# A change to a kernel

A Trainium2 kernel in Tile. Each change is traced through the code before it is run; then its result is given, and at the end why.

## The inputs

From the reference program:

~~~python
D_MODEL = 2048
BATCH = 1
SEQ = 256
DEPTH = 1
CHUNK = 64
H_A = 8
DK_A = 128
DV_A = 128
D_A = H_A * DK_A
H_B = 8
DH_B = 128
D_B = H_B * DH_B
N_PAST_CHUNKS = 8
BAND = N_PAST_CHUNKS + 1
REL_FUTURE = CHUNK - 1
REL_PAST = 2 * CHUNK - 1
N_REL = REL_FUTURE + REL_PAST + 1
D_FF = -(-8 * D_MODEL // (3 * 256)) * 256
N_IN = 4 * D_A + 3 * D_B + 2 * D_MODEL
EPS = 1e-6
HEAD_DIM = 128
MIX_WIDTH = D_MODEL
NSA_HEADS = MIX_WIDTH // 2 // HEAD_DIM
NSA_KV_GROUPS = 2
NSA_HPG = NSA_HEADS // NSA_KV_GROUPS
MOBA_HEADS = MIX_WIDTH // 2 // HEAD_DIM
CMP_LEN = 32
CMP_STRIDE = 16
CMP_HIDDEN = HEAD_DIM
SEL_LEN = 64
SEL_TOPK = 16
WINDOW = 512
MOBA_BLOCK = 256
MOBA_TOPK = 3
D_FF_2 = 4 * D_MODEL
ROPE_THETA = 10000.0
NSA_Q_CHUNK = 64
MOBA_Q_CHUNK = 16
NSA_Q_W = NSA_HEADS * HEAD_DIM
NSA_KV_W = NSA_KV_GROUPS * HEAD_DIM
NSA_GATE_W = 3 * NSA_HEADS
MOBA_W = MOBA_HEADS * HEAD_DIM
IN_WIDTHS = (NSA_Q_W,) + (NSA_KV_W,) * 6 + (NSA_GATE_W, MOBA_W, MOBA_W, MOBA_W)
def setup_inputs(seed=0):
    out = dict(first_inputs(seed))
    for name, value in second_inputs(seed + 1).items():
        if name != "x":
            out[name + "_2"] = value
    return out
def setup_inputs(seed=0):
    import zlib
    import numpy as np
    out = dict(_drawn_inputs(seed))
    spreads = {}
    factors = {'b_gate': 8.0,
     'norm_mix': 5.456,
     'norm_ffn': 15.317,
     'hgrn_lb_logits': 2.867,
     'hgrn_out_gain': 7.875,
     'q_gain': 8.0,
     'k_gain': 8.0,
     'rel_bias': 22.733,
     'b_ada_2': 12.529,
     'pre_norm_mix_2': 47.143,
     'post_norm_mix_2': 200.0,
     'cmp_k_pos_2': 64.0,
     'cmp_v_pos_2': 165.602,
     'pre_norm_ffn_2': 200.0,
     'post_norm_ffn_2': 200.0,
     'cmp_k_w1_2': 4.017,
     'cmp_k_w2_2': 4.114,
     'cmp_v_w1_2': 3.511,
     'cmp_v_w2_2': 2.873}
    for name, (base, spread) in spreads.items():
        noise = np.random.default_rng([zlib.crc32(name.encode()), seed]).standard_normal(out[name].shape)
        drawn = base * np.exp(spread * noise) if base else spread * noise
        out[name] = __import__('jax').numpy.asarray(drawn.astype(out[name].dtype))
    for name, factor in factors.items():
        out[name] = (out[name] * factor).astype(out[name].dtype)
    return out
~~~

## The kernel

This version passes the check below. Parts that the changes do not touch are left out, as marked.

~~~python
from contextlib import ExitStack
import numpy as np
import concourse.bacc as bacc
import concourse.bass as bass
from concourse import mybir
from concourse.bass_utils import run_bass_kernel_spmd
from concourse.tile import TileContext
F32 = mybir.dt.float32
F32R = mybir.dt.float32r
U8 = mybir.dt.uint8
AF = mybir.ActivationFunctionType
OP = mybir.AluOpType
# ... lines 13 to 36 left out
def shape_constants():
# ... lines 38 to 66 left out
    for m in LEVELS:
        r = t % (2 * m)
        masks.append(((r < m)[:, None] & (r >= m)[None, :] & ((t // (2 * m))[:, None] == (t // (2 * m))[None, :])))
    masks.append(np.eye(128, dtype=bool))
# ... lines 71 to 78 left out
class Task:
    def __init__(self, gen, prio, kind):
        self.gen, self.prio, self.kind, self.ready = gen, prio, kind, 0.0
class Prog:
# ... lines 83 to 85 left out
    MARGIN = 0.2
    SLACK = {-2: 99.0, -1: 99.0, 0: 4.0, 1: 3.0, 2: 3.5}
    def __init__(self, tc, ins, out, dbg=None, stop=99):
# ... lines 89 to 92 left out
        self.cur = 0.0
# ... lines 94 to 108 left out
    def slot(self, t, pool, tag, bufs):
        k = (id(pool), tag)
        self.turn[k] = n = self.turn.get(k, -1) + 1
        self.place[t.tensor.name if hasattr(t, "tensor") else t.name] = (k, n % bufs)
    def spans(self, ap):
        name = ap.tensor.name
        lo = hi = ap.offset
        for st, n in list(ap.ap)[1:]:
            if st < 0:
                lo += st * (n - 1)
            else:
                hi += st * (n - 1)
        p = self.place.get(name, name)
        return [(p, i) for i in range(lo // 128, hi // 128 + 1)]
# ... lines 123 to 132 left out
    def op(self, eng, dur, outs, ins):
# ... lines 134 to 158 left out
        self.cur = max(self.cur, done + self.LAT)
        if self.log is not None:
            self.log[eng].append((t, end, outs[0].tensor.name, ins))
# ... lines 162 to 173 left out
    def act(self, out, in_, func=AF.Copy, tset=None, **kw):
        want = tset or SETS.get(func)
        if want and want != self.set:
            self.nc.scalar.preload_act_table_set(want)
            self.set = want
            self.clk["at"] += 1.3
        extra = [v for v in kw.values() if not isinstance(v, (int, float))]
        acc = [kw["accum_out"]] if "accum_out" in kw else []
        fixed = (0.051 if self.in_psum(in_) else 0.094) + 0.093 * len(extra)
        self.op("at", self.width(in_) / 1200.0 + fixed, [out] + acc, [in_] + extra)
        self.nc.scalar.activation(out=out, in_=in_, func=func, **kw)
    @staticmethod
    def in_psum(ap):
        return ap.tensor.name[0] in "asd" and ap.tensor.name.split("_")[0] in ("acc", "s0", "s1", "s2", "d0")
# ... lines 188 to 190 left out
    def tt(self, out, a, b, op):
        self.vec(out, (a, b))
        self.nc.vector.tensor_tensor(out=out, in0=a, in1=b, op=op)
# ... lines 194 to 196 left out
    def ts(self, out, a, s1, op0, s2=None, op1=None):
        self.vec(out, (a,), 960.0 if self.in_psum(a) else 1920.0, (s1, s2))
        kw = {"op1": op1} if op1 is not None else {}
        self.nc.vector.tensor_scalar(out=out, in0=a, scalar1=s1, scalar2=s2, op0=op0, **kw)
# ... lines 201 to 219 left out
        self.nc.vector.copy_predicated(out, mask, data)
    def mm(self, out, lhsT, rhs, start=True, stop=True):
        n = self.width(out)
        if lhsT.dtype == F32R:
            c = max(n + 6, 257 if n > 128 else 511)
        else:
            c = max(4 * n + 12, 1022 if n < 96 and self.width(lhsT) > 64 else 500)
        self.op("pe", c / 2400.0, [out], [lhsT, rhs])
        self.nc.tensor.matmul(out, lhsT, rhs, start=start, stop=stop)
    def tr(self, out, in_):
        p = in_.shape[0]
        self.op("pe", 0.11, [out], [in_, self.ident])
        self.nc.tensor.transpose(out, in_, self.ident[:p, :p])
    def dma(self, out, in_):
        n = self.width(out) * out.shape[0] * 4
        ks = self.spans(out)
        t = max(self.clk["sp"], self.now, self.ready_at([in_], "sp"))
        for k in ks:
            for d in (self.wr, self.rd):
                t = max(t, d.get(k, (0.0,))[0] + self.LAT)
        self.clk["sp"] = t + 0.475
        t = max(self.clk["dma"], t + 1.1)
        self.clk["dma"] = end = t + n / 360e3
        for k in ks:
            self.wr[k] = (end + 1.5, "dma")
        self.cur = max(self.cur, end + 1.5)
        if self.log is not None:
            self.log["dma"].append((t, end, out.tensor.name, [in_]))
        self.nc.sync.dma_start(out=out, in_=in_)
    def spawn(self, gen, prio=1, kind=None):
        t = Task(gen, prio, kind)
        t.ready = self.cur
        self.queue.append(t)
    def admit(self):
        for t in list(self.queue):
            lim = self.limits.get(t.kind)
            if lim is not None and sum(x.kind == t.kind for x in self.tasks) >= lim:
                continue
            self.queue.remove(t)
            self.tasks.append(t)
    def run(self, t):
        self.cur = 0.0
        try:
            r = next(t.gen)
        except StopIteration:
            self.tasks.remove(t)
            return True
        if r == "wait":
            return False
# ... lines 269 to 275 stand in the diff
    def poll(self):
        for h in list(self.hooks):
            if h[0]():
                self.hooks.remove(h)
                h[1]()
    def pump(self, force=False):
        ran = False
        while True:
            self.poll()
            self.admit()
            moved = False
            for t in sorted(self.tasks, key=lambda t: t.prio):
                slack = self.SLACK[t.prio]
                if not force and (t.ready > self.pe or max(self.at, self.dv) > self.pe + slack):
                    continue
                if self.run(t):
                    moved = ran = True
            if not moved or force:
                return ran
    def stall(self):
        if not self.pump():
            due = [t.ready for t in self.tasks if t.ready > self.pe]
            eng = max(self.at, self.dv)
            nxt = min(due) if due else self.pe + 0.3
            self.now = min(max(nxt, self.pe + 0.1), max(eng, nxt))
            self.stalls += 1
            if self.stalls > 20000:
                raise RuntimeError(f"stuck: {[(t.kind, t.ready) for t in self.tasks]} {[t.kind for t in self.queue]} p={self.p}")
    def get(self, kind="s"):
        while True:
            if not self.free[kind]:
                yield "wait"
                continue
            i = min(self.free[kind], key=lambda i: self.busy((id(self.psum), f"{kind}{i}"), 0))
            late = self.busy((id(self.psum), f"{kind}{i}"), 0) - self.pe
            if late <= 0.05:
                break
            yield late
        self.free[kind].remove(i)
        shape = [128, 512] if kind == "s" else [128, 2, 512]
        self.uid += 1
        t = self.psum.tile(shape, F32, tag=f"{kind}{i}", name=f"{kind}{i}_{self.uid}", bufs=1)
        self.slot(t, self.psum, f"{kind}{i}", 1)
        return t, (kind, i)
    def rel(self, k):
        self.free[k[0]].append(k[1])
    def raw_get(self):
        i = self.raw_free.pop(0)
        self.uid += 1
        return self.tile(self.rawp, [128, 1024], f"raw{i}"), i
    def add_groups(self, groups):
        for g in groups:
            for i, kc in enumerate(g.chunks):
                if i % 2 == 0:
                    self.pairs.append((g, i))
                self.items.append((g, i, kc, len(self.pairs) - 1, i % 2))
# ... lines 332 to 347 left out
    def split_ahead(self):
        while self.next_pair < len(self.pairs):
            pi = self.next_pair
            la = 2 if any(t.prio < 0 for t in self.tasks) else self.LA
# ... lines 352 to 364 left out
            if pool == "h":
                h, l = (a[:, 1, 8 * j:8 * j + 8].rearrange("p a b -> p (a b)").rearrange("p (j n) -> p j n", j=2)
                        for a in (self.hh, self.hl))
# ... lines 368 to 370 left out
            for a, b, c in self.halves(pi, h, l, src):
                self.act(a, c)
                self.tt(b, c, a.bitcast(F32), OP.subtract)
            self.ring[pi] = (h, l, slot)
            self.raw_free.append(s)
# ... lines 376 to 380 left out
    def add_ring(self, pool, n):
        for j in range(n):
            self.ring_free.append((pool, j))
# ... lines 384 to 388 left out
    def emit(self, tb):
# ... lines 390 to 393 left out
        ps = g.acc[tb][:, :g.n]
        h, l, slot = self.ring[pi]
# ... lines 396 to 401 left out
        if tb == 1 and w == 1:
            del self.ring[pi]
            self.ring_free.append(slot)
        if last:
            self.cur = 0.0
            g.evac(tb, ps)
    def main(self, until):
# ... lines 409 to 413 left out
        while self.p[1] < until:
# ... lines 415 to 437 left out
            due = [t.ready for t in self.tasks if t.ready > self.pe]
# ... lines 439 to 452 left out
        h, l, slot = self.ring[pi]
# ... lines 454 to 459 left out
    def split_rows(self, ps, hi, lo, scale=None):
        kw = {} if scale is None else {"scale": scale}
        self.act(hi, ps, AF.Copy, **kw)
        if scale is None:
            self.tt(lo, ps, hi.bitcast(F32), OP.subtract)
        else:
            self.stt(lo, ps, scale, hi.bitcast(F32), OP.mult, OP.subtract)
    def rstd_of(self, r, ss, n):
        for _ in self.rstd_steps(r, ss, n):
            pass
    def rstd_steps(self, r, ss, n):
        self.ts(ss, ss, -0.5 / n, OP.mult, -0.5 * EPS, OP.add)
        yield
        self.act(r, ss, AF.Ln, scale=-2.0)
        self.act(r, r, AF.Exp, scale=-0.5)
        yield
        if self.width(r) == 1:
            self.stt(ss, r, r, ss, OP.mult, OP.mult)
        else:
            self.tt(ss, ss, r, OP.mult)
            self.tt(ss, ss, r, OP.mult)
        self.stt(r, ss, 1.5, r, OP.add, OP.mult)
    def row_rstd(self, tb, r, ss):
        ss = ss[:, 4 * tb:4 * tb + 4]
        self.sum4(ss)
        for _ in self.rstd_steps(r, ss[:, 0:1], D):
            if tb:
                yield
    def tile(self, pool, shape, tag, bufs=1, dtype=F32):
        self.uid += 1
        t = pool.tile(list(shape), dtype, tag=tag, name=f"{tag}_{self.uid}", bufs=bufs)
        self.slot(t, pool, tag, bufs)
        return t
    def pool(self, name, side):
        self.uid += 1
        g = self.tc.tile_pool(name=f"{name}{self.uid}", bufs=1, side=side, reuse_waits="tile")
# ... lines 496 to 504 left out
    def build(self):
# ... lines 506 to 514 left out
        base = es.enter_context(tc.tile_pool(name="base", bufs=1, side="left"))
        self.base = base
        self.rawp = es.enter_context(tc.tile_pool(name="rawp", bufs=1, side="left"))
        ringp = es.enter_context(tc.tile_pool(name="ringp", bufs=1, side="left"))
        self.psum = es.enter_context(tc.tile_pool(name="psum", bufs=1, space=PSUM))
# ... lines 520 to 531 left out
    def phase1(self):
# ... lines 533 to 554 left out
        def xsplit(k):
# ... lines 556 to 558 left out
            self.stt(xl[:, k], v[:, k % 4], g, xh[:, k].bitcast(F32), OP.mult, OP.subtract)
# ... lines 560 to 567 left out
        def setup():
            for k in range(1, 16):
# ... lines 570 to 573 left out
                if k % 4 == 3:
                    self.raw_free.append(xs[k // 4][1])
# ... lines 576 to 581 left out
            self.tt(m, self.col("lb0", 0, 8), self.col("lb1", 0, 8), OP.max)
            self.tt(e0, self.col("lb0", 0, 8), m, OP.subtract)
            self.tt(e1, self.col("lb1", 0, 8), m, OP.subtract)
            self.act(e0, e0, AF.Exp)
            self.act(e1, e1, AF.Exp)
            self.tt(m, e0, e1, OP.add)
            self.recip(m, m)
            self.tt(self.lb, e0, m, OP.mult)
            self.ts(self.lb, self.lb, 2.0 ** -63, OP.max)
            self.ts(self.omlb, self.lb, -1.0, OP.mult, 1.0, OP.add)
            self.tt(gqk, self.col("q_gain"), self.col("k_gain"), OP.mult)
            self.ts(gqk, gqk, SCALE, OP.mult)
            yield
            yield from self.lb_rows(hgp, 0)
            sq = self.stat[:, 4:8]
            for tb in range(2):
# ... lines 598 to 603 left out
                for i, (t, s) in enumerate(two):
                    self.act(t, t, AF.Square, accum_out=sq[:, 2 * i + tb:2 * i + tb + 1])
                    self.raw_free.append(s)
            self.raw_keep = 1
            yield
            self.tt(sq[:, 0:2], sq[:, 0:2], sq[:, 2:4], OP.add)
            self.rstd_of(rstd, sq[:, 0:2], D)
            self.done.add("rs")
            self.act(self.cs, self.col("c", 0, 16), AF.Sigmoid)
            self.tt(self.cs, self.cs, self.col("c", 0, 16), OP.mult)
            for dst, src, o, n in ((lmat[:, 0:576], ins["cst"], 128, 576), (lmat[:, 576:1152], ins["cst"], 704, 576),
# ... lines 615 to 621 left out
                self.raw_free.append(s)
# ... lines 623 to 631 left out
        self.spawn(setup(), 0)
# ... lines 633 to 640 left out
        def G(c0, evac, **kw):
            groups.append(Group(w, q16, c0, 512, lhs, evac, **kw))
# ... lines 643 to 661 left out
        P = {}
        def open2():
# ... lines 664 to 671 left out
            self.spawn(self.gemv(P["gm"]), 2, "gemv")
# ... lines 673 to 689 left out
        def ev_pa(j):
            def ev(tb, ps):
                t = gate[0, tb]
                self.tt(t, ps, t, OP.mult)
            return ev
        def ev_pb(j):
            def ev(tb, ps):
                m, t = gate[0, tb], gate[1, tb]
                self.tt(t, ps, t, OP.mult)
                self.tt(m, m, t, OP.add)
                self.spawn(self.to_split(m, P["mh"], P["ml"], 4 * j, tb, ("m", j, tb)), 0)
# ... lines 701 to 706 left out
        for j in range(4):
            groups.append(Group(w, q16, 7168 + 512 * j, 512, lhs, ev_gate(0, j), pre=open2 if j == 0 else None))
            groups.append(Group(w, q16, 9216 + 512 * j, 512, lhs, ev_gate(1, j)))
            groups.append(Group("w_proj_a", [0, 1], 512 * j, 512, lhs_y(0), ev_pa(j), need=lambda tb, k: ("hgd", k)))
            groups.append(Group("w_proj_b", [0, 1], 512 * j, 512, lhs_y(8), ev_pb(j), need=lambda tb, k: ("atd", k)))
# ... lines 712 to 716 left out
        def open3():
# ... lines 718 to 722 left out
            self.hh = self.tile(P["h"], [128, 2, 16, 128], "hh", dtype=F32R)
            self.hl = self.tile(P["h"], [128, 2, 16, 128], "hl", dtype=F32R)
# ... lines 725 to 728 left out
        ss, rs = self.stat[:, 48:56], self.stat[:, 56:58]
        def post3(tb, j):
            sl = self.xr[:, tb, 512 * j:512 * (j + 1)]
            ps, k = yield from self.get()
# ... lines 733 to 735 left out
            self.act(jk, sl, AF.Square, accum_out=ss[:, 4 * tb + j:4 * tb + j + 1])
# ... lines 737 to 740 left out
            self.tt(j4, p4, gain, OP.mult)
            self.split_rows(j4, self.hh[:, tb, 4 * j:4 * j + 4], self.hl[:, tb, 4 * j:4 * j + 4])
            self.rel(k)
            self.done.add(("h1", j, tb))
            if j == 3:
                self.sum4(ss[:, 4 * tb:4 * tb + 4])
                self.rstd_of(rs[:, tb:tb + 1], ss[:, 4 * tb:4 * tb + 1], D)
                self.done.add(("rs2", tb))
        def ev3(j):
            def ev(tb, ps):
# ... lines 751 to 753 left out
                self.tt(sl, ps, sl, OP.add)
                self.spawn(post3(tb, j), 0)
            return ev
        self.add_groups([Group("w_out", q16, 512 * j, 512, lhs_m, ev3(j), lag=4,
                               need=lambda tb, k: ("m", k // 4, tb)) for j in range(4)])
        end3 = len(self.items)
        if self.stop <= 3:
            self.main(len(self.items))
            self.finish_tasks()
            self.dump("x1", self.xr)
            for n in ("close_e", "close_m", "close_gm", "close_h", "close_x"):
                P[n]()
            return
        NEXT = 2
        def open4():
            P["close_e"]()
            P["close_m"]()
            P["f"], P["close_f"] = self.pool("ffn", "left")
            P["fh"] = self.tile(P["f"], [128, 24, T], "fh", dtype=F32R)
            P["fl"] = self.tile(P["f"], [128, 24, T], "fl", dtype=F32R)
            P["ext"], P["close_ext"] = self.pool("ext", "right")
            self.add_ring(P["ext"], NEXT)
            self.done.add("p4")
        self.hook(lambda: self.p[1] >= end3 and ("rs2", 0) in self.done and ("rs2", 1) in self.done, open4)
        def lhs_h(tb, k):
            return self.hh[:, tb, k], self.hl[:, tb, k]
        def ev_fg(j):
            def ev(tb, ps):
                while "p4" not in self.done:
                    self.stall()
                r = rs[:, tb:tb + 1]
                sg = self.tile(P["f"], [128, 512], "fs", 2)
                self.act(sg, ps, AF.Sigmoid, scale=r)
                g = self.tile(P["f"], [128, 512], f"fg{tb}")
                gate["f", tb] = g
                self.stt(g, ps, r, sg, OP.mult, OP.mult)
            return ev
        def ev_fu(j, part, jl):
            def ev(tb, ps):
                hd = self.tile(P["f"], [128, 512], "fs", 2)
                self.stt(hd, ps, rs[:, tb:tb + 1], gate["f", tb], OP.mult, OP.mult)
                self.spawn(self.to_split(hd, P["fh"], P["fl"], 4 * jl, tb, ("hid", j, tb)), 0)
            return ev
        def ev5(j, last):
            def ev(tb, ps):
                sl = self.xr[:, tb, 512 * j:512 * (j + 1)]
                self.tt(sl, ps, sl, OP.add)
                if last:
# ... lines 802 to 809 stand in the diff
            for j in range(j0, j1):
                for half, ev in ((0, ev_fg(j)), (1, ev_fu(j, part, j - j0))):
                    groups.append(Group("w_ffn_in", q16, half * DFF + 512 * j, 512, lhs_h, ev, lag=4,
                                        need=(lambda tb, k: ("h1", k // 4, tb)) if part == 0 and j == 0 else None))
            def lhs_f(tb, k, o=4 * j0):
                sl = slice(tb * 128, (tb + 1) * 128)
                return P["fh"][:, k - o, sl], P["fl"][:, k - o, sl]
            for j in range(4):
                groups.append(Group("w_ffn_out", range(j0, j1), 512 * j, 512, lhs_f, ev5(j, part == 1),
                                    lag=LAG5 if part and j > 1 else 4, need=lambda tb, k: ("hid", k // 4, tb)))
        self.add_groups(groups)
        end5 = len(self.items)
        self.hook(lambda: self.p[1] >= end5 - 4 * 20, lambda: self.lend_h(end5))
        self.P = P
        if self.stop <= 5:
            self.main(len(self.items))
            self.finish_tasks()
            self.dump("x2", self.xr)
            self.dump("mod", self.modc)
            self.dump("h2", self.hh.bitcast(F32))
            for n in ("close_f", "close_gm", "close_ext", "close_h", "close_x"):
                P[n]()
            return
        self.phase6(end5, NEXT)
    def phase6(self, end5, NEXT):
        nc, ins, P = self.nc, self.ins, self.P
        w = "w_in_2"
        q16 = [0, 1, 2, 3]
        ss = self.stat[:, 48:56]
        def lhs_h(tb, k):
            return self.hh[:, tb, k], self.hl[:, tb, k]
        def open6():
            P["close_f"]()
            P["close_gm"]()
            P["o"], P["close_o"] = self.pool("ot", "left")
            P["r"], P["close_r"] = self.pool("rope", "left")
            P["n"], P["close_n"] = self.pool("nsa", "left")
            self.oh = self.tile(P["o"], [128, 16, T], "oh", dtype=F32R)
            self.ol = self.tile(P["o"], [128, 16, T], "ol", dtype=F32R)
            r, n = P["r"], P["n"]
            self.rc = self.tile(r, [128, 4, 128], "rc")
            self.tri = self.tile(r, [128, 256], "tri")
            self.cm = self.tile(n, [128, 2, 16], "cm")
            o = 128 + 9 * 128
            self.dma(self.tri, ins["cst"][:, o:o + 256])
            self.dma(self.cm, ins["cst"][:, o + 256:o + 288].rearrange("p (b n) -> p b n", b=2))
            self.dma(self.rc, ins["cst"][:, o + 288:o + 800].rearrange("p (b n) -> p b n", b=4))
            self.kT = self.tile(n, [128, 2, 528], "kT")
# ... lines 858 to 868 left out
        self.hook(lambda: self.p[1] >= end5 and ("h2", 3, 1) in self.done and "gemv" in self.done, open6)
        def wait(*keys):
            while not all(k in self.done for k in keys):
                self.stall()
        def rope(tb, ps, nh):
# ... lines 874 to 880 left out
            t3 = t[:, :n].rearrange("p (h d) -> p h d", h=nh)
            u3 = u[:, :n].rearrange("p (h two d) -> p h two d", h=nh, two=2)
            p3 = type(ps)(ps.tensor, ps.offset, [list(ps.ap[0]), [128, nh], [1, 128]])
            self.tt(t3, p3, cos, OP.mult)
            self.tt(u3, swap, sin, OP.mult)
            self.tt(t[:, :n], t[:, :n], u[:, :n], OP.add)
            return t
        def heads_t(t, nh, dst, key, use_act=True):
            ps, k = yield from self.get()
# ... lines 890 to 894 left out
            self.done.add(key)
        def ev_ks(kind):
            def ev(tb, ps):
# ... lines 898 to 902 left out
                self.spawn(heads_t(t, 2, self.kT[:, :, o:o + 128], ("nk", kind, tb)), 0)
# ... lines 904 to 908 left out
        def ev_kc(tb, ps):
# ... lines 910 to 912 left out
            self.spawn(heads_t(t, 4, self.cx[:, :, tb * 128:(tb + 1) * 128], ("cx", tb)), 0)
            self.raw_keep = 1
            if tb == 1:
                self.spawn(self.compress(), 0)
        def ev_qn(s):
            def ev(tb, ps):
                t = rope(tb, ps, 4)
                self.spawn(heads_t(t, 4, self.qT[:, 4 * s:4 * s + 4, tb * 128:(tb + 1) * 128], ("nq", s, tb)), 0)
                if tb == 1:
                    for j in range(4):
                        self.spawn(self.nsa_head(4 * s + j), 1, "ns")
            return ev
        self.ms = {}
        def ev_m(s, what):
            def ev(tb, ps):
# ... lines 928 to 934 left out
                if what == "v":
                    self.act(dst[:, tb], ps)
                    if tb == 1:
                        for j in range(4):
                            self.spawn(self.moba_head(s, j), 1, "mo")
                else:
                    t = rope(tb, ps, 4)
                    self.spawn(heads_t(t, 4, dst[:, :, tb * 128:(tb + 1) * 128], ("m" + what, s, tb)), 0)
# ... lines 943 to 955 left out
        def need(tb, k):
            return ("h2", k // 4, tb)
# ... lines 958 to 965 left out
        for s in range(2):
            for i, what in enumerate("qkv"):
                groups.append(Group(w, q16, 2584 + 1024 * i + 512 * s, 512, lhs_h, ev_m(s, what)))
# ... lines 969 to 973 left out
            self.dump("ol", self.ol.bitcast(F32))
            for n in ("close_n", "close_r", "close_o", "close_mo", "close_h", "close_x"):
                P[n]()
            return
        def open7():
            P["close_n"]()
            P["g"], P["close_g"] = self.pool("g7", "left")
            self.og = self.tile(P["g"], [128, 2, D], "og")
            self.gg = self.tile(P["g"], [128, D], "gg")
            self.spawn(self.gate_rows(2, self.gg, "gg2"), 0)
        def ns_done():
            return all(("nsd", h) in self.done for h in range(8))
        def open_ext():
            P["close_mo"]()
            P["ext"], P["close_ext"] = self.pool("ext", "right")
            self.add_ring(P["ext"], NEXT)
        self.hook(ns_done, open7)
        self.hook(lambda: "mop" in self.done and all(("mod_", h) in self.done for h in range(8)), open_ext)
        def lhs_o(tb, k):
            sl = slice(tb * 128, (tb + 1) * 128)
            return self.oh[:, k, sl], self.ol[:, k, sl]
        s2 = self.stat[:, 0:8]
        def sums7(tb, j, ps):
            jk = self.tile(P["g"], [128, 512], "gt", 2)
            self.act(jk, ps, AF.Square, accum_out=ss[:, 4 * tb + j:4 * tb + j + 1])
            js = slice(512 * j, 512 * (j + 1))
            self.tt(self.og[:, tb, js], ps, self.gg[:, js], OP.mult)
        def ev7(j):
            def ev(tb, ps):
                wait("gg2")
                if j < 3:
                    sums7(tb, j, ps)
                else:
                    self.spawn(post7(tb, ps), tb - 2)
            return ev
        def post7(tb, ps):
            yield
            sums7(tb, 3, ps)
            if tb:
                yield
            r = self.stat[:, 60 + tb:61 + tb]
            yield from self.row_rstd(tb, r, ss)
            bufs = []
            for j in range(4):
                js = slice(512 * j, 512 * (j + 1))
                x = self.xr[:, tb, js]
                self.stt(x, self.og[:, tb, js], r, x, OP.mult, OP.add)
                if tb:
# ... lines 1022 to 1028 stand in the diff
                         for j in range(4)])
        end7 = len(self.items)
        self.hook(lambda: self.p[1] >= end7 - 4 * 16, lambda: self.lend_h(end7))
        def open8():
            P["close_g"]()
            P["close_r"]()
            P["close_o"]()
            P["u"], P["close_u"] = self.pool("ffn2", "left")
            P["uh"] = self.tile(P["u"], [128, 16, T], "uh", dtype=F32R)
            P["ul"] = self.tile(P["u"], [128, 16, T], "ul", dtype=F32R)
            self.fa = self.tile(P["u"], [128, 2, D], "fa")
            self.gg = self.tile(P["u"], [128, D], "gg")
            self.spawn(self.gate_rows(5, self.gg, "gg5"), 1)
            self.done.add("p8")
        self.hook(lambda: self.p[1] >= end7 and ("h3", 3, 0) in self.done and ("h3", 3, 1) in self.done, open8)
        def ev8(qd, j):
            def ev(tb, ps):
                wait("p8")
                t = self.tile(P["u"], [128, 512], "ut", 3)
                self.act(t, ps, AF.Relu)
                self.act(t, t, AF.Square)
                self.spawn(self.to_split(t, P["uh"], P["ul"], 4 * j, tb, ("u", qd, j, tb)), 0)
            return ev
        def ev9(qd, j):
            def ev(tb, ps):
                js = slice(512 * j, 512 * (j + 1))
                f = self.fa[:, tb, js]
                if qd == 0:
                    self.act(f, ps)
                    return
                self.tt(f, ps, f, OP.add)
                if qd == 3:
                    self.spawn(post9(tb, j), 0)
            return ev
        def post9(tb, j):
            js = slice(512 * j, 512 * (j + 1))
            f = self.fa[:, tb, js]
            jk = self.tile(P["u"], [128, 512], "ut", 3)
            self.act(jk, f, AF.Square, accum_out=ss[:, 4 * tb + j:4 * tb + j + 1])
            yield
            self.tt(f, f, self.gg[:, js], OP.mult)
            if j < 3:
                return
            r = self.stat[:, 60 + tb:61 + tb]
            self.sum4(ss[:, 4 * tb:4 * tb + 4])
            self.rstd_of(r, ss[:, 4 * tb:4 * tb + 1], D)
            for i in range(4):
                sl = slice(512 * i, 512 * (i + 1))
# ... lines 1077 to 1081 left out
        for qd in range(4):
            for j in range(4):
                groups.append(Group("w_up", q16, 2048 * qd + 512 * j, 512, lhs_h, ev8(qd, j), lag=LAG8 if qd == 0 and j < 2 else 4,
                                    need=(lambda tb, k: ("h3", k // 4, tb)) if qd == 0 and j == 0 else None))
# ... lines 1086 to 1088 left out
            for j in range(4):
                groups.append(Group("w_down", range(4 * qd, 4 * qd + 4), 512 * j, 512, lhs_u, ev9(qd, j),
# ... lines 1091 to 1097 left out
    def gate_rows(self, piece, dst, key):
        for j in range(4):
            ps, k = yield from self.get()
            for c in range(4):
                o = 16 * piece + 4 * j + c
# ... lines 1103 to 1106 left out
        self.done.add(key)
    def compress(self):
        P = self.P
        while not (("cx", 0) in self.done and ("cx", 1) in self.done):
            yield "wait"
        for kv in range(2):
            blk = self.tile(P["c"], [128, 32, 30], "blk", 1)
            pos = self.cpos[:, kv, :, None].to_broadcast([128, 32, 15])
            for g in range(2):
                x = self.cx[:, 2 * kv + g]
                win = type(x)(x.tensor, x.offset, [list(x.ap[0]), [1, 32], [16, 15]])
                self.tt(blk[:, :, 15 * g:15 * g + 15], win, pos, OP.add)
            ps, k = yield from self.get()
            for part in range(4):
# ... lines 1121 to 1130 left out
                self.raw_free.append(s)
# ... lines 1132 to 1134 left out
            self.tt(sb[:30], ps[:30, :128], sb[:30], OP.mult)
            self.rel(k)
            yield
            ps, k = yield from self.get()
# ... lines 1139 to 1143 left out
            ps, k = yield from self.get()
# ... lines 1145 to 1157 left out
    def nsa_head(self, h):
        P = self.P
        g = h // 4
        keys = ["cmp"] + [("nq", g, tb) for tb in range(2)] + [("nk", i, tb) for i in range(2) for tb in range(2)] + [
            ("ng", 0), ("ng", 1)]
        while not all(k in self.done for k in keys):
# ... lines 1164 to 1168 left out
        ps, k = yield from self.get()
        self.mm(ps[:, :272], q[:, 0:128], kT[:, 0:272])
        d, kd = yield from self.get("d")
# ... lines 1172 to 1196 left out
        for tb in range(2):
            o = 12 + 3 * tb
            self.tt(sm[:, o:o + 3], sm[:, o:o + 3], self.ng[:, tb, 3 * h:3 * h + 3], OP.mult)
        for i in range(6):
            sl = S[:, cuts[i]:cuts[i + 1]]
            self.ts(sl, sl, sm[:, 12 + i:13 + i], OP.mult)
        yield
        d, kd = yield from self.get("d")
        for b, offs in ((0, (16, 288, 416, 0)), (1, (144, 544, 672, 272))):
            for i in range(3):
                self.tr(d[:, b, i * 128:(i + 1) * 128], S[:, offs[i]:offs[i] + 128])
            self.tr(d[:16, b, 384:512], S[:, offs[3]:offs[3] + 16])
        yield
        PT = self.tile(n, [128, 2, 384], "nPT", 2)
        PcT = self.tile(n, [16, 2, 128], "nPc", 2)
        self.act(PT, d[:, :, 0:384])
        self.vcopy(PcT, d[:16, :, 384:512])
        self.rel(kd)
        yield
        ps, k = yield from self.get()
        gs = slice(g * 128, (g + 1) * 128)
        for b in range(2):
            self.mm(ps[:, 0:256], self.vs[:, b, 0, gs], PT[:, b, 0:256], b == 0, False)
            self.mm(ps[:, 128:256], self.vs[:, b, 1, gs], PT[:, b, 256:384], False, False)
        self.mm(ps[:, 0:256], self.vc[:, gs], PcT.rearrange("p b t -> p (b t)"), False, True)
        yield
        self.split_rows(ps[:, :T], self.oh[:, h], self.ol[:, h])
        self.rel(k)
        self.done.add(("nsd", h))
    def moba_head(self, s, j):
        while not all(("m" + c, s, tb) in self.done for c in "qk" for tb in range(2)):
            yield "wait"
        h = 4 * s + j
        yield from self.softmax_head(self.P["mo"], "m", self.ms[s, "q"][:, j], self.ms[s, "k"][:, j],
                                     self.tri[:, 128:], self.tri, SCALE, self.ms[s, "v"], j,
                                     self.oh[:, 8 + h], self.ol[:, 8 + h])
        self.done.add(("mod_", h))
    def sum4(self, s):
        self.vec(s[:, 0:1], (s,))
        self.nc.vector.tensor_reduce(out=s[:, 0:1], in_=s, axis=AX.X, op=OP.add)
    def square(self, sl, acc, pool, tag, key):
        yield
        jk = self.tile(pool, [128, 512], tag, 2)
        self.act(jk, sl, AF.Square, accum_out=acc)
        self.done.add(key)
    def to_split(self, src, hi, lo, c0, tb, key):
        ps, k = yield from self.get()
        for c in range(4):
            self.tr(ps[:, c * 128:(c + 1) * 128], src[:, c * 128:(c + 1) * 128])
        yield
        sl = slice(tb * 128, (tb + 1) * 128)
        p4 = ps.rearrange("p (c t) -> p c t", c=4)
# ... lines 1249 to 1255 stand in the diff
            yield "wait"
# ... lines 1257 to 1264 stand in the diff
        self.ts(t, self.xr[:, tb, 512 * j:512 * (j + 1)], r, OP.mult)
        yield
# ... lines 1267 to 1289 stand in the diff
            c0, j = self.gq[n]
            t = self.tile(pool, [128, 2, 512], "graw", 2)
            self.dma(t, self.block("w_ada", 256 * j, c0, 512))
            self.gt[n] = self.wr[self.spans(t)[0]][0]
            self.gtile[n] = t
        return True
    def gemv(self, pool):
        nc = self.nc
        acc = self.tile(pool, [128, 512], "gacc")
        start = self.pe
        n = 0
        self.gq = [(2048 * piece + 512 * blk, j) for piece in (0, 1, 3, 4, 2, 5) for blk in range(4) for j in range(8)]
        self.gt, self.gtile = {}, {}
        for piece in (0, 1, 3, 4, 2, 5):
            for blk in range(4):
                for j in range(8):
                    if n >= len(self.gq):
                        raise RuntimeError
                    while self.pe < start + n * self.gemv_pace or not self.gload(n, pool):
                        yield "wait"
                    self.gload(n + 1, pool)
                    while self.pe < self.gt[n]:
                        yield "wait"
                    t = self.gtile.pop(n)
                    n += 1
                    for i in range(2):
                        c = self.cs[:, 2 * j + i:2 * j + i + 1]
                        if i + j == 0:
                            self.ts(acc, t[:, i], c, OP.mult)
                        else:
                            self.stt(acc, t[:, i], c, acc, OP.mult, OP.add)
                    if j < 7:
                        yield 0.0
                yield
                ps, k = yield from self.get()
                for c in range(4):
                    self.tr(ps[:, c * 128:(c + 1) * 128], acc[:, c * 128:(c + 1) * 128])
                yield
                o = 16 * piece + 4 * blk
                self.vec(self.modc[:, o:o + 4], (ps,), 960.0 / 128)
                nc.vector.tensor_reduce(
                    out=self.modc[:, o:o + 4], in_=ps.rearrange("p (c t) -> p c t", c=4), axis=AX.X, op=OP.add)
                self.rel(k)
            m = self.modc[:, 16 * piece:16 * piece + 16]
            self.tt(m, m, self.col("b_ada", 16 * piece, 16), OP.add)
            gain = self.col({0: "pre_mix", 2: "post_mix", 3: "pre_ffn", 5: "post_ffn"}[piece // 3 * 3 + (0 if piece % 3 == 1 else 2)], 0, 16)
            if piece % 3 == 1:
                self.stt(m, m, 1.0, gain, OP.add, OP.mult)
            elif piece % 3 == 2:
                self.tt(m, m, gain, OP.mult)
            self.done.add(("mod", piece))
        self.done.add("gemv")
    def wait_for(self, key):
        def f():
            while key not in self.done:
# ... lines 1345 to 1350 left out
    def lb_rows(self, hgp, s):
        ps, k = yield from self.get()
# ... lines 1353 to 1369 left out
    def to_kq(self, src, S, w, tb, s):
        ps, k = yield from self.get()
# ... lines 1372 to 1377 left out
    def ev_f(self, hgp, s):
        def ev(tb, ps):
# ... lines 1380 to 1388 left out
            self.tt(sg, sg, oml, OP.mult)
            self.tt(sg, sg, lbr, OP.add)
# ... lines 1391 to 1393 left out
            self.tt(S["ll"][:, tb], sg, S["lh"][:, tb].bitcast(F32), OP.subtract)
            self.spawn(self.to_kq(kk, S, 0, tb, s), 0)
        return ev
    def spawn_now(self, gen):
        self.spawn(gen, 0)
        self.pump()
    def ev_q(self, hgp, s):
        def ev(tb, ps):
# ... lines 1402 to 1407 left out
            self.spawn(self.to_kq(kk, S, 1, tb, s), 0)
        return ev
    def ev_g(self, hgp, s, lmat, masks):
        def ev(tb, ps):
# ... lines 1412 to 1416 left out
            if tb == 1:
                for j in range(4):
                    self.spawn(self.hgrn_head(hgp, S, s, j, lmat, masks), 1, "hg")
        return ev
    def ev_i(self, hgp, s):
        def ev(tb, ps):
# ... lines 1423 to 1428 left out
            else:
                self.act(S["v"][:, tb], ps)
                self.spawn(self.late_scale(S["v"], s, tb), 1)
# ... lines 1432 to 1438 left out
    def hgrn_head(self, hgp, S, s, j, lmat, masks):
# ... lines 1440 to 1447 left out
        ps, k = yield from self.get()
        for tb in range(2):
# ... lines 1450 to 1455 left out
        for half in range(2):
            ex = self.tile(hgp, [128, 4, T], "ex", 2)
            for tb in range(2):
                ps, k = yield from self.get()
# ... lines 1460 to 1473 left out
            for i, m in enumerate(lv):
# ... lines 1475 to 1477 left out
                self.tt(e, e, sel, OP.mult)
                if i % 2 == 1:
                    yield
            for i in range(0, 4, 2):
                ps, k = yield from self.get()
# ... lines 1483 to 1502 left out
        ps, k = yield from self.get()
# ... lines 1504 to 1508 left out
        ss = self.tile(hgp, [128, 4], "ss", 2)
        for tb in range(2):
            self.act(y[:, tb], ps[:, tb * 128:(tb + 1) * 128], AF.Square, accum_out=ss[:, tb:tb + 1])
        self.rstd_of(ss[:, 2:4], ss[:, 0:2], 128)
        yield
        for tb in range(2):
            self.stt(y[:, tb], ps[:, tb * 128:(tb + 1) * 128], ss[:, 2 + tb:3 + tb], S["g"][:, tb, hs], OP.mult, OP.mult)
        self.rel(k)
        yield
        ps, k = yield from self.get()
        for tb in range(2):
            self.tr(ps[:, tb * 128:(tb + 1) * 128], y[:, tb])
        yield
        self.split_rows(ps[:, :T], self.x1["yh"][:, h], self.x1["yl"][:, h], self.col("out_gain", h))
# ... lines 1523 to 1530 left out
    def ev_qk(self, atp, s, w):
        def ev(tb, ps):
# ... lines 1533 to 1537 left out
            ss = self.tile(atp, [128, 8], "ass", 2)
            self.act(t, ps, AF.Copy, scale=self.rstd1[:, tb:tb + 1])
            self.spawn(self.qk_post(atp, S, t, ss, tb, s, w), 0)
        return ev
    def qk_post(self, atp, S, t, ss, tb, s, w):
        junk = self.tile(atp, [128, 384], "aP", 2)[:, :128]
        for j in range(4):
            self.act(junk, t[:, j * 128:(j + 1) * 128], AF.Square, accum_out=ss[:, j:j + 1])
        self.rstd_of(ss[:, 4:8], ss[:, 0:4], 128)
        yield
        t3 = t.rearrange("p (h d) -> p h d", h=4)
        self.tt(t3, t3, ss[:, 4:8, None].to_broadcast([128, 4, 128]), OP.mult)
        yield
        ps, k = yield from self.get()
# ... lines 1552 to 1562 left out
    def ev_v(self, atp, s):
        def ev(tb, ps):
            S = self.aset(atp, s)
            self.act(S["v"][:, tb], ps, AF.Copy, scale=self.rstd1[:, tb:tb + 1])
            if tb == 1:
                for j in range(4):
                    self.spawn(self.attn_head(atp, S, s, j), 1, "at")
        return ev
    def attn_head(self, atp, S, s, j):
# ... lines 1572 to 1582 left out
        yield from self.softmax_head(atp, "a", qT, kT, back0, back, 1.0, S["v"], j,
                                     self.x1["yh"][:, 8 + h], self.x1["yl"][:, 8 + h])
        self.done.add(("atd", h))
    def softmax_head(self, pool, tag, qT, kT, add0, add1, scale, v, j, oh, ol):
        ps, k = yield from self.get()
# ... lines 1588 to 1590 left out
        P = self.tile(pool, [128, 384], tag + "P", 2)
# ... lines 1592 to 1605 left out
        ps, k = yield from self.get()
# ... lines 1607 to 1613 left out
        ps, k = yield from self.get()
# ... lines 1615 to 1618 left out
        self.split_rows(ps[:, :T], oh, ol)
# ... lines 1620 to 1664 left out
~~~

## The check

Each version is built for the chip and then run in the instruction-level simulator with its race detector on. The run must end, and the outputs must be finite and agree with the reference within bounds. A version can fail by a data race, a semaphore race, a deadlock, NaN or inf, wrong values, a read of memory that it has not written, or a refusal by the build. The simulator fills memory that was never written with NaN and refuses most reads of bytes that still belong to an earlier tile. Tile gives a tile its slot at its first write; tiles of one tag take their slots in the order in which the code first writes them, while other ready work may be reordered; a deadlock over slots is found when the kernel is built.

## Change 1, to the kernel above

~~~diff
--- before.py
+++ after.py
@@ -269,7 +269,7 @@
         if isinstance(r, float):
             t.ready = self.pe + r
         else:
-            t.ready = max(self.cur, self.pe) + self.MARGIN
+            t.ready = max(self.cur, self.pe) + (self.MARGIN if t.prio >= 0 else 0.0)
         return True
     def hook(self, cond, act):
         self.hooks.append((cond, act))
@@ -802,8 +802,8 @@
                     self.spawn(self.square(sl, ss[:, 4 * tb + j:4 * tb + j + 1], P["f"], "fs", ("sq", tb, j)), tb - 2 if j == 3 else 0)
                     if j == 3:
                         if "bufs" not in P:
-                            P["bufs"] = [self.tile(P["f"], [128, 512], f"fg{i}") for i in range(2)]
-                        self.spawn(self.norm_mod(tb, ss, 0, P["bufs"], P["f"], "fs", "h2", [("sq", tb, i) for i in range(4)]), tb - 2)
+                            P["bufs"] = [self.tile(P["f"], [128, 512], f) for f in ("fg0", "fg1", "ft0", "ft1")]
+                        self.spawn(self.norm_mod(tb, ss, 0, P["bufs"], "h2", [("sq", tb, i) for i in range(4)]), tb - 2)
             return ev
         groups = []
         for part, (j0, j1) in enumerate(((0, 6), (6, 11))):
@@ -1022,7 +1022,7 @@
                     yield
                 self.act(self.og[:, tb, js], x, AF.Square, accum_out=s2[:, 4 * tb + j:4 * tb + j + 1])
                 bufs.append(self.og[:, tb, js])
-            yield from self.norm_mod(tb, s2, 3, bufs, P["g"], "gt", "h3")
+            yield from self.norm_mod(tb, s2, 3, bufs, "h3")
         def need_o(tb, k):
             return ("nsd", k) if k < 8 else ("mod_", k - 8)
         self.add_groups([Group("w_o", q16, 512 * j, 512, lhs_o, ev7(j), lag=LAG7 if j > 1 else 4, need=need_o)
@@ -1249,7 +1249,7 @@
         self.split_rows(p4, hi[:, c0:c0 + 4, sl], lo[:, c0:c0 + 4, sl])
         self.rel(k)
         self.done.add(key)
-    def norm_mod(self, tb, ss, piece, bufs, pool, tag, key, keys=[]):
+    def norm_mod(self, tb, ss, piece, bufs, key, keys=[]):
         if tb:
             yield
         while not all(k in self.done for k in keys + [("mod", piece), ("mod", piece + 1)]):
@@ -1257,8 +1257,8 @@
         r = self.stat[:, 58 + tb:59 + tb]
         yield from self.row_rstd(tb, r, ss)
         for j in range(4):
-            self.spawn(self.norm_mod_part(tb, j, r, piece, bufs, pool, tag, key), tb - 2)
-    def norm_mod_part(self, tb, j, r, piece, bufs, pool, tag, key):
+            self.spawn(self.norm_mod_part(tb, j, r, piece, bufs, key), tb - 2)
+    def norm_mod_part(self, tb, j, r, piece, bufs, key):
         while not bufs:
             yield "wait"
         t = bufs.pop(0)
@@ -1267,23 +1267,27 @@
         ps, k = yield from self.get()
         for c in range(4):
             self.tr(ps[:, c * 128:(c + 1) * 128], t[:, c * 128:(c + 1) * 128])
-        bufs.append(t)
-        yield
-        t2 = self.tile(pool, [128, 512], tag, 2)
+        yield
         sl = slice(tb * 128, (tb + 1) * 128)
         shift = self.modc[:, 16 * piece + 4 * j:16 * piece + 4 * j + 4]
         scale = self.modc[:, 16 * piece + 16 + 4 * j:16 * piece + 20 + 4 * j]
         if j % 2 == 0:
             for c in range(4):
-                self.act(t2[:, c * 128:(c + 1) * 128], ps[:, c * 128:(c + 1) * 128], AF.Identity,
+                self.act(t[:, c * 128:(c + 1) * 128], ps[:, c * 128:(c + 1) * 128], AF.Identity,
                          scale=scale[:, c:c + 1], bias=shift[:, c:c + 1])
         else:
-            t3, p3 = (a.rearrange("p (c t) -> p c t", c=4) for a in (t2, ps))
+            t3, p3 = (a.rearrange("p (c t) -> p c t", c=4) for a in (t, ps))
             self.tt(t3, p3, scale[:, :, None].to_broadcast([128, 4, 128]), OP.mult)
+            yield
             self.tt(t3, t3, shift[:, :, None].to_broadcast([128, 4, 128]), OP.add)
         self.rel(k)
-        t4 = t2.rearrange("p (c t) -> p c t", c=4)
-        self.split_rows(t4, self.hh[:, tb, 4 * j:4 * j + 4], self.hl[:, tb, 4 * j:4 * j + 4])
+        yield
+        t4 = t.rearrange("p (c t) -> p c t", c=4)
+        hi, lo = self.hh[:, tb, 4 * j:4 * j + 4], self.hl[:, tb, 4 * j:4 * j + 4]
+        self.act(hi, t4)
+        yield
+        self.tt(lo, t4, hi.bitcast(F32), OP.subtract)
+        bufs.append(t)
         self.done.add((key, j, tb))
     def gload(self, n, pool):
         if n < len(self.gq) and n not in self.gt:
~~~

### Trace

1. Hunks, in order.
- `run`: a bare `yield` from a task with prio below 0 gets `t.ready` without the 0.2 `MARGIN`. This is build-time ordering only.
- `ev5`: `P["bufs"]` goes from two tiles (`fg0`, `fg1`) to four (`fg0`, `fg1`, `ft0`, `ft1`), each [128, 512] fp32 in `P["f"]`. The call loses `pool, tag`.
- `post7`: the call loses `P["g"], "gt"`.
- `norm_mod` and `norm_mod_part`: signatures shortened to match.
- `norm_mod_part` body: `t2` is gone, the PSUM result goes back into `t`, yields are added, the split is written out, and `bufs.append(t)` moves to the end.

2. Arguments. Phase 5 calls `norm_mod(tb, ss, 0, P["bufs"], "h2", [...])` against `(tb, ss, piece, bufs, key, keys=[])`: six positions, and the list lands in `keys`. Phase 7 passes `s2, 3, bufs, "h3"`, with `keys` empty. The spawn passes `(tb, j, r, piece, bufs, key)`, which is the new signature. Both printed callers are converted.

3. Is a byte of `t` read before it is written? `self.ts(t, self.xr[...], r, OP.mult)` writes all 512 columns. Four `tr` calls read them. Then for j = 0, 2 four `act` calls write columns 0:128, 128:256, 256:384 and 384:512. For j = 1, 3 one `tt` writes the full [128, 4, 128] view, and the second `tt` updates it in place with identical element order. `ft0` and `ft1` are thus first written by `ts`, before any read.

4. Could the overwrite of `t` beat the transposes? The acts read `ps`, which the transposes write, so they follow the data. The write after read on `t` is between tiles that Tile tracks, and it supplies the semaphores. Chunk c of the act writes `t` chunk c, and transpose c has read it. Closed by `self.act(t[:, c * 128:(c + 1) * 128], ps[:, c * 128:(c + 1) * 128]`.

5. Operands. The act takes a PSUM source, an SBUF fp32 destination, and [P,1] scale and bias. `tt` has one PSUM input plus an SBUF broadcast; the Trainium skill's PSUM page allows a VectorE instruction one tensor input from PSUM, and there is just one. `self.act(hi, t4)` defaults to `AF.Copy` into an F32R slice, exactly what `split_rows` does with `scale=None`. `self.tt(lo, t4, hi.bitcast(F32), OP.subtract)` is that helper's second line. The values are unchanged.

6. PSUM release. For odd j, `rel(k)` comes after the second `tt`, which no longer reads `ps`. The extra yield only keeps the slot unavailable longer. For even j it follows the acts. In neither case is `ps` read after `rel`.

7. Can buffers and PSUM slots form a waiting cycle? A part pops `t`, then waits in `get`. A holder of an `s` slot among the parts already owns its buffer, so it proceeds to `rel`, then to `bufs.append(t)`. First trip in phase 5: tb 0, j = 0..3 take all four buffers. tb 1, j = 0 sees an empty list and yields "wait". After the first append it pops. Last trip: tb 1, j = 3 pops the eighth. Nothing that a holder needs is held by a waiter on buffers. In phase 7 each tb has its own list of four `og` slices and four parts, so none waits.

8. Slots of `fg0` and `fg1`. Their last gate tiles were read by `ev_fu`'s `stt` on `gate["f", tb]`, for j up to 10, before the last w_ffn_out groups. `P["bufs"]` is made once, in `ev5(3, True)`. No further `fg` tile is requested. The `fs` tag loses a user, `t2`, and keeps `square` with two slots.

9. `og` in phase 7. `bufs.append(self.og[:, tb, js])` follows the `Square` that uses it as junk, and the gained values were read by the preceding `stt` into `x`. The new writes of `t` therefore overwrite dead bytes. tb 0 and tb 1 use disjoint halves.

10. Pool closing. `open6` fires on `("h2", 3, 1)` and "gemv", then runs `P["close_f"]()`. `open8` fires on `("h3", 3, 0)` and `("h3", 3, 1)`, then closes `g`. Previously everything after the last yield was one piece, with `t2` written and split in it. Now the split runs after yields. Could j = 3 mark itself done while j = 2 still has its `lo` subtract to emit from a buffer in the closed pool?

11. Rough times from the model, with T = 0 at rstd. `ts` is about 0.40 each, so the parts are ready near 0.4, 0.8, 1.2 and 1.6. Transposes take 0.44 in all per part. Acts for j = 0 are 4 × (0.107 + 0.051 + 0.186) ≈ 1.38, ending near 2.2, and those for j = 2 end near 3.6. Suppose j = 3 had a slot at once and its two `tt` ended before j = 2's acts. Its `hi` would then be emitted ahead of j = 2's, and it would finish first. That could be a failure.

12. Correction of that assumption: `in_psum` names `s0`, `s1`, `s2`, so the `s` kind appears to have three slots. j = 0, 1, 2 hold them. `rel` for j = 0 comes with its acts, but `late <= 0.05` in `get` holds j = 3 until those acts end, near 2.2. Transposes to about 2.7, first `tt` to about 3.3, second to about 3.9: j = 3 becomes ready for `hi` after j = 2 (3.6). Then j = 2's `hi` is emitted first and its `lo` is ready first. In a common pump pass, the stable sort on equal prio also runs j = 2 before j = 3. The poll falls between passes. The order holds by about 0.3, not by a key.

13. tb 0 against tb 1 under the `open6` condition: tb 0 parts have prio -2, spawn earlier, and tb 1's last part needs a later pop from the shared list. tb 1 j = 0..2 pop before j = 3. j = 1 has the same number of yields as j = 3 and starts earlier. These close. The margin change touches all parts alike.

14. Space. `ft0` and `ft1` add 2 × 2 KiB per partition to `ffn` if those tags are new. fh and fl are 24 KiB each, `fs` 4 KiB, `fg` 4 KiB: the printed part becomes 60 KiB. `base` and the ring sizes are left out, so the total cannot be formed. `u` in phase 8 prints 16 + 16 + 16 + 8 + 6 = 62 KiB, but the pools beside it differ.

15. `hh` and `hl`: the writes `self.hh[:, tb, 4 * j:4 * j + 4]` keep their slices, and `self.done.add((key, j, tb))` still comes after both, so the matmuls gated by `need` see complete halves. The lending logic is left out and unchanged.

16. Weighing. Data flow, engine rules, buffer counts and done keys all close. The riskiest new access is the delayed read of `t4` by `lo` against the closing of `f` and `g`. The three `s` slots and the `late <= 0.05` test put j = 3 behind j = 2, though narrowly. The unseen space total is the second risk. The forecast is a pass, with some doubt over pool closing and over space.

Verdict before the run: it passes the check (chance of passing: 66 in 100).

### Result

The version passed the check.

## Why change 1 passed

A near version deadlocked:

~~~text
DeadlockException: Deadlock detected!
Tile raw2_3471_12190 (needed by I-12191, InstDMACopy from kernel.py::248) is waiting for a slot of tag 'raw2' of pool 'rawp' (bufs=1); all of that tag's slots are held by raw2_3425_11982.
Tile fs_3464_12163 (needed by I-12164, InstTensorTensor from kernel.py::193) is waiting for a slot of tag 'fs' of pool 'ffn1826' (bufs=2); all of that tag's slots are held by fs_3460_12139, fs_3463_12153.
If the tiles on a line above must be live at the same time, raise bufs= for their tag or give some of them another tag.
  line 1666, in kernel: with TileContext(nc) as tc:
~~~

From that version to this one (the hunks that bear on the fault; 3 others are left out):

~~~diff
--- before.py
+++ after.py
@@ -803,6 +803,6 @@
                     if j == 3:
                         if "bufs" not in P:
-                            P["bufs"] = [self.tile(P["f"], [128, 512], f"fg{i}") for i in range(2)]
-                        self.spawn(self.norm_mod(tb, ss, 0, P["bufs"], P["f"], "fs", "h2", [("sq", tb, i) for i in range(4)]), tb - 2)
+                            P["bufs"] = [self.tile(P["f"], [128, 512], f) for f in ("fg0", "fg1", "ft0", "ft1")]
+                        self.spawn(self.norm_mod(tb, ss, 0, P["bufs"], "h2", [("sq", tb, i) for i in range(4)]), tb - 2)
             return ev
         groups = []
@@ -1268,7 +1268,5 @@
         for c in range(4):
             self.tr(ps[:, c * 128:(c + 1) * 128], t[:, c * 128:(c + 1) * 128])
-        bufs.append(t)
-        yield
-        t2 = self.tile(pool, [128, 512], tag, 2)
+        yield
         sl = slice(tb * 128, (tb + 1) * 128)
         shift = self.modc[:, 16 * piece + 4 * j:16 * piece + 4 * j + 4]
@@ -1276,8 +1274,8 @@
         if j % 2 == 0:
             for c in range(4):
-                self.act(t2[:, c * 128:(c + 1) * 128], ps[:, c * 128:(c + 1) * 128], AF.Identity,
+                self.act(t[:, c * 128:(c + 1) * 128], ps[:, c * 128:(c + 1) * 128], AF.Identity,
                          scale=scale[:, c:c + 1], bias=shift[:, c:c + 1])
         else:
-            t3, p3 = (a.rearrange("p (c t) -> p c t", c=4) for a in (t2, ps))
+            t3, p3 = (a.rearrange("p (c t) -> p c t", c=4) for a in (t, ps))
             self.tt(t3, p3, scale[:, :, None].to_broadcast([128, 4, 128]), OP.mult)
             yield
@@ -1285,9 +1283,10 @@
         self.rel(k)
         yield
-        t4 = t2.rearrange("p (c t) -> p c t", c=4)
+        t4 = t.rearrange("p (c t) -> p c t", c=4)
         hi, lo = self.hh[:, tb, 4 * j:4 * j + 4], self.hl[:, tb, 4 * j:4 * j + 4]
         self.act(hi, t4)
         yield
         self.tt(lo, t4, hi.bitcast(F32), OP.subtract)
+        bufs.append(t)
         self.done.add((key, j, tb))
     def gload(self, n, pool):
~~~

In this change a part now spreads its work over several yields between the PSUM result and the `lo` subtract, so parts interleave. The tile holding that result stays live across those yields. The near version took it with `t2 = self.tile(pool, [128, 512], tag, 2)`, tag `fs` with two slots, and had already run `bufs.append(t)`. So the two-entry list did not limit how many `t2` were live. A third part could emit its first write before the older two had emitted their last reads. The message says this of `fs`: fs_3464, needed by I-12164, an InstTensorTensor, waits while fs_3460 and fs_3463 hold both slots. I-12164 is likely the odd-j multiply; the holders are likely other parts whose split comes later. The raw2 line is likely a follow-on; the message does not show the link.

Here the result goes back into `t`, and `bufs.append(t)` comes after `self.tt(lo, t4, hi.bitcast(F32), OP.subtract)`. With `while not bufs: yield "wait"`, a part gets a buffer only once its previous user has emitted every read. No `fs` slot is requested inside a part. The rule comes from the code and the message. Before the change, `t2` was written, split and read with no yield between.

On a chip. No chip run of this version is shown, and a pass in the simulator leaves that open.

The trace in hindsight. The forecast was right. Step 7 decided it: the list is the limit, and a holder always reaches `bufs.append(t)`. Step 8 noted that `fs` "loses a user, `t2`", but did not ask whether two slots of `fs` could hold parts split by yields, the fault of the near version. Step 16 ranked pool closing and space above it. The 60 and 62 KiB sums, 1.38 for four acts and the eight pops recount correctly. Steps 12 and 13 rest on a guess, that three `s` slots exist and rough model times hold; step 14 on left-out pool sizes. The pass settles the space doubt, and shows that the close order did no harm in this build.

To carry over. When yields are added inside a task that holds a rotating tile, count how many such tasks can be between first write and last read, and check that something limits them to the tag's slots. A free list limits them only if the return stands after the last read, or before it with no yield between.
